# Mixer tail: branch projections moved ahead of the output products, with a per-branch PSUM bank table and new waits

A Trainium2 kernel in raw Bass, reviewed for correctness before it was run.

## The reference

~~~python
import math
import jax, jax.numpy as jnp
from jax import lax
import numpy as np
D_MODEL = 1024
BATCH = 1
SEQ = 256
DEPTH = 2
D_CONV = 256
CONV_WIDTH = 3
D_SSM = 256
SSM_GROUP = 16
N_SSM_GROUPS = D_SSM // SSM_GROUP
SSM_STATE = 64
DT_MIN = 1e-3
DT_MAX = 1e-1
N_Q_HEADS = 8
N_KV_HEADS = 2
HEAD_DIM = 64
D_ATTN = N_Q_HEADS * HEAD_DIM
D_KV = N_KV_HEADS * HEAD_DIM
WINDOW = 128
BLOCK = 128
N_BRANCH = 3
D_FF = 2816
ALPHA = (2 * DEPTH) ** 0.25
BETA = (8 * DEPTH) ** -0.25
LN_EPS = 1e-5
D_IN = 3 * D_CONV + D_SSM + D_ATTN + 2 * D_KV + N_BRANCH * D_MODEL
kernel_name = 'hybrid_gated_conv_s5_swa_macaron_deepnorm'
def layer_norm(x, g, b):
    xf = x.astype(jnp.float32)
    mu = jnp.mean(xf, axis=-1, keepdims=True)
    var = jnp.mean(jnp.square(xf - mu), axis=-1, keepdims=True)
    y = (xf - mu) * lax.rsqrt(var + LN_EPS)
    return (y * g.astype(jnp.float32) + b.astype(jnp.float32)).astype(x.dtype)
def swiglu(x, w_gate, w_up, w_down):
    return (jax.nn.silu(x @ w_gate) * (x @ w_up)) @ w_down
def short_conv_mixer(b_gate, c_gate, h, conv_w, conv_b):
    z = c_gate * h
    kern = conv_w[:, None, :].astype(z.dtype)
    y = lax.conv_general_dilated(z, kern, window_strides=(1,), padding=[(CONV_WIDTH - 1, 0)],
                                 dimension_numbers=('NWC', 'WIO', 'NWC'), feature_group_count=D_CONV)
    return b_gate * (y + conv_b)
def s5_mixer(u, a_re, a_im, log_dt, b_re, b_im, c_re, c_im, d_skip, w_glu):
    f32 = jnp.float32
    bsz, s, _ = u.shape
    uf = u.astype(f32).reshape(bsz, s, N_SSM_GROUPS, SSM_GROUP)
    lr = a_re.astype(f32)
    li = a_im.astype(f32)
    dt = jnp.exp(log_dt.astype(f32))[:, None]
    mag = jnp.exp(lr * dt)
    ang = li * dt
    abar_re = mag * jnp.cos(ang)
    abar_im = mag * jnp.sin(ang)
    nr = abar_re - 1.0
    ni = abar_im
    den = lr * lr + li * li
    coef_re = (nr * lr + ni * li) / den
    coef_im = (ni * lr - nr * li) / den
    br = b_re.astype(f32)
    bi = b_im.astype(f32)
    bbar_re = coef_re[..., None] * br - coef_im[..., None] * bi
    bbar_im = coef_re[..., None] * bi + coef_im[..., None] * br
    bu_re = jnp.einsum('bsgc,gpc->bsgp', uf, bbar_re)
    bu_im = jnp.einsum('bsgc,gpc->bsgp', uf, bbar_im)
    aa_re = jnp.broadcast_to(abar_re, bu_re.shape)
    aa_im = jnp.broadcast_to(abar_im, bu_im.shape)
    def combine(e1, e2):
        a1r, a1i, b1r, b1i = e1
        a2r, a2i, b2r, b2i = e2
        return (a2r * a1r - a2i * a1i,
                a2r * a1i + a2i * a1r,
                a2r * b1r - a2i * b1i + b2r,
                a2r * b1i + a2i * b1r + b2i)
    _, _, xs_re, xs_im = lax.associative_scan(combine, (aa_re, aa_im, bu_re, bu_im), axis=1)
    y = (jnp.einsum('bsgp,gcp->bsgc', xs_re, c_re.astype(f32))
         - jnp.einsum('bsgp,gcp->bsgc', xs_im, c_im.astype(f32)))
    y = y + d_skip.astype(f32).reshape(N_SSM_GROUPS, SSM_GROUP) * uf
    y = jax.nn.gelu(y.reshape(bsz, s, D_SSM))
    y = y * jax.nn.sigmoid(y @ w_glu.astype(f32))
    return y.astype(u.dtype)
def sliding_window_attention(q, k, v, sinks):
    f32 = jnp.float32
    bsz, s, _ = q.shape
    nb = s // BLOCK
    grp = N_Q_HEADS // N_KV_HEADS
    qb = q.astype(f32).reshape(bsz, nb, BLOCK, N_KV_HEADS, grp, HEAD_DIM) * (HEAD_DIM ** -0.5)
    kb = k.astype(f32).reshape(bsz, nb, BLOCK, N_KV_HEADS, HEAD_DIM)
    vb = v.astype(f32).reshape(bsz, nb, BLOCK, N_KV_HEADS, HEAD_DIM)
    pad = ((0, 0), (1, 0), (0, 0), (0, 0), (0, 0))
    kk = jnp.concatenate([jnp.pad(kb, pad)[:, :-1], kb], axis=2)
    vv = jnp.concatenate([jnp.pad(vb, pad)[:, :-1], vb], axis=2)
    scores = jnp.einsum('bnqhgd,bnkhd->bnhgqk', qb, kk)
    qpos = jnp.arange(BLOCK)[:, None] + BLOCK
    kpos = jnp.arange(2 * BLOCK)[None, :]
    diff = qpos - kpos
    band = (diff >= 0) & (diff < WINDOW)
    has_prev = (jnp.arange(nb) > 0)[:, None, None] | (kpos >= BLOCK)[None]
    mask = band[None] & has_prev
    scores = jnp.where(mask[None, :, None, None], scores, -jnp.inf)
    sink = sinks.astype(f32).reshape(N_KV_HEADS, grp)[None, None, :, :, None, None]
    m = jnp.maximum(jnp.max(scores, axis=-1, keepdims=True), sink)
    p = jnp.exp(scores - m)
    probs = p / (jnp.sum(p, axis=-1, keepdims=True) + jnp.exp(sink - m))
    out = jnp.einsum('bnhgqk,bnkhd->bnqhgd', probs, vv)
    return out.reshape(bsz, s, D_ATTN).astype(q.dtype)
def hybrid_mixer(x, w_in, conv_w, conv_b, ssm_a_re, ssm_a_im, ssm_log_dt, ssm_b_re, ssm_b_im,
                 ssm_c_re, ssm_c_im, ssm_d, ssm_w_glu, attn_sinks, w_br_conv, w_br_ssm, w_br_attn, w_out):
    bsz, s, _ = x.shape
    proj = x @ w_in
    widths = [D_CONV, D_CONV, D_CONV, D_SSM, D_ATTN, D_KV, D_KV]
    offs = [int(o) for o in np.cumsum(widths)]
    b_g, c_g, h, u, q, k, v, gates = jnp.split(proj, offs, axis=-1)
    y_conv = short_conv_mixer(b_g, c_g, h, conv_w, conv_b) @ w_br_conv
    y_ssm = s5_mixer(u, ssm_a_re, ssm_a_im, ssm_log_dt, ssm_b_re, ssm_b_im,
                     ssm_c_re, ssm_c_im, ssm_d, ssm_w_glu) @ w_br_ssm
    y_attn = sliding_window_attention(q, k, v, attn_sinks) @ w_br_attn
    g = jax.nn.sigmoid(gates).reshape(bsz, s, N_BRANCH, D_MODEL)
    merged = g[:, :, 0] * y_conv + g[:, :, 1] * y_ssm + g[:, :, 2] * y_attn
    return merged @ w_out
def setup_inputs(seed: int = 0) -> dict:
    key = jax.random.key(seed)
    ks = jax.random.split(key, 32)
    L = DEPTH
    def nrm(k, shape, scale):
        return jax.random.normal(k, shape, jnp.float32) * scale
    def gain(k):
        return 1.0 + nrm(k, (L, D_MODEL), 0.01)
    n_idx = jnp.arange(SSM_STATE, dtype=jnp.float32)
    return {
        'x': nrm(ks[0], (BATCH, SEQ, D_MODEL), 1.0),
        'ffn1_w_gate': nrm(ks[1], (L, D_MODEL, D_FF), D_MODEL ** -0.5),
        'ffn1_w_up': nrm(ks[2], (L, D_MODEL, D_FF), D_MODEL ** -0.5),
        'ffn1_w_down': nrm(ks[3], (L, D_FF, D_MODEL), BETA * D_FF ** -0.5),
        'ln1_g': gain(ks[4]),
        'ln1_b': nrm(ks[5], (L, D_MODEL), 0.01),
        'w_in': nrm(ks[6], (L, D_MODEL, D_IN), D_MODEL ** -0.5),
        'conv_w': nrm(ks[7], (L, CONV_WIDTH, D_CONV), CONV_WIDTH ** -0.5),
        'conv_b': nrm(ks[8], (L, D_CONV), 0.01),
        'ssm_a_re': -0.5 + nrm(ks[9], (L, N_SSM_GROUPS, SSM_STATE), 0.01),
        'ssm_a_im': jnp.pi * n_idx + nrm(ks[10], (L, N_SSM_GROUPS, SSM_STATE), 0.01),
        'ssm_log_dt': jax.random.uniform(ks[11], (L, N_SSM_GROUPS), jnp.float32,
                                         math.log(DT_MIN), math.log(DT_MAX)),
        'ssm_b_re': nrm(ks[12], (L, N_SSM_GROUPS, SSM_STATE, SSM_GROUP), (2 * SSM_GROUP) ** -0.5),
        'ssm_b_im': nrm(ks[13], (L, N_SSM_GROUPS, SSM_STATE, SSM_GROUP), (2 * SSM_GROUP) ** -0.5),
        'ssm_c_re': nrm(ks[14], (L, N_SSM_GROUPS, SSM_GROUP, SSM_STATE), SSM_STATE ** -0.5),
        'ssm_c_im': nrm(ks[15], (L, N_SSM_GROUPS, SSM_GROUP, SSM_STATE), SSM_STATE ** -0.5),
        'ssm_d': nrm(ks[16], (L, D_SSM), 1.0),
        'ssm_w_glu': nrm(ks[17], (L, D_SSM, D_SSM), D_SSM ** -0.5),
        'attn_sinks': nrm(ks[18], (L, N_Q_HEADS), 0.5),
        'w_br_conv': nrm(ks[19], (L, D_CONV, D_MODEL), D_CONV ** -0.5),
        'w_br_ssm': nrm(ks[20], (L, D_SSM, D_MODEL), D_SSM ** -0.5),
        'w_br_attn': nrm(ks[21], (L, D_ATTN, D_MODEL), D_ATTN ** -0.5),
        'w_out': nrm(ks[22], (L, D_MODEL, D_MODEL), BETA * D_MODEL ** -0.5),
        'ln2_g': gain(ks[23]),
        'ln2_b': nrm(ks[24], (L, D_MODEL), 0.01),
        'ffn2_w_gate': nrm(ks[25], (L, D_MODEL, D_FF), D_MODEL ** -0.5),
        'ffn2_w_up': nrm(ks[26], (L, D_MODEL, D_FF), D_MODEL ** -0.5),
        'ffn2_w_down': nrm(ks[27], (L, D_FF, D_MODEL), BETA * D_FF ** -0.5),
        'ln3_g': gain(ks[28]),
        'ln3_b': nrm(ks[29], (L, D_MODEL), 0.01),
    }
def reference(x, ffn1_w_gate, ffn1_w_up, ffn1_w_down, ln1_g, ln1_b, w_in, conv_w, conv_b,
              ssm_a_re, ssm_a_im, ssm_log_dt, ssm_b_re, ssm_b_im, ssm_c_re, ssm_c_im, ssm_d,
              ssm_w_glu, attn_sinks, w_br_conv, w_br_ssm, w_br_attn, w_out, ln2_g, ln2_b,
              ffn2_w_gate, ffn2_w_up, ffn2_w_down, ln3_g, ln3_b):
    for l in range(DEPTH):
        x = layer_norm(ALPHA * x + 0.5 * swiglu(x, ffn1_w_gate[l], ffn1_w_up[l], ffn1_w_down[l]),
                       ln1_g[l], ln1_b[l])
        mix = hybrid_mixer(x, w_in[l], conv_w[l], conv_b[l], ssm_a_re[l], ssm_a_im[l], ssm_log_dt[l],
                           ssm_b_re[l], ssm_b_im[l], ssm_c_re[l], ssm_c_im[l], ssm_d[l], ssm_w_glu[l],
                           attn_sinks[l], w_br_conv[l], w_br_ssm[l], w_br_attn[l], w_out[l])
        x = layer_norm(ALPHA * x + mix, ln2_g[l], ln2_b[l])
        x = layer_norm(ALPHA * x + 0.5 * swiglu(x, ffn2_w_gate[l], ffn2_w_up[l], ffn2_w_down[l]),
                       ln3_g[l], ln3_b[l])
    return x
_drawn_inputs = setup_inputs
def setup_inputs(seed=0):
    import zlib
    import numpy as np
    out = dict(_drawn_inputs(seed))
    spreads = {}
    factors = {'ln1_g': 3.669,
     'ln1_b': 3.439,
     'conv_b': 29.411,
     'ssm_a_re': 64.0,
     'ssm_a_im': 60.688,
     'ssm_log_dt': 62.656,
     'ssm_b_re': 64.0,
     'ssm_b_im': 64.0,
     'ssm_c_re': 64.0,
     'ssm_c_im': 64.0,
     'attn_sinks': 61.76,
     'ln2_g': 3.932,
     'ln2_b': 3.821,
     'ln3_g': 3.776,
     'ln3_b': 3.771}
    for name, (base, spread) in spreads.items():
        noise = np.random.default_rng([zlib.crc32(name.encode()), seed]).standard_normal(out[name].shape)
        drawn = base * np.exp(spread * noise) if base else spread * noise
        out[name] = __import__('jax').numpy.asarray(drawn.astype(out[name].dtype))
    for name, factor in factors.items():
        out[name] = (out[name] * factor).astype(out[name].dtype)
    return out
~~~

## The kernel before

This version passed the check below.

Parts that the change does not touch are left out, as marked.

~~~python
import math
from contextlib import ExitStack
import concourse.bass as bass
from concourse import mybir
F32 = mybir.dt.float32
F32R = mybir.dt.float32r
BF16 = mybir.dt.bfloat16
ALU = mybir.AluOpType
ACT = mybir.ActivationFunctionType
AX = mybir.AxisListType
P = 128
DEPTH, D, SEQ, DFF = 2, 1024, 256, 2816
KC = D // P
NT = SEQ // P
ALPHA = (2 * DEPTH) ** 0.25
EPS = 1e-5
SLOTS = 3
CHUNK = 2048
STEPS = DFF // 256
FFN_CHUNKS = 3 * STEPS
PROJ_CHUNKS = 19
MIX_CHUNKS = PROJ_CHUNKS + 8
LAYER_CHUNKS = 2 * FFN_CHUNKS + MIX_CHUNKS
MIX0 = FFN_CHUNKS
FFN0 = (0, FFN_CHUNKS + MIX_CHUNKS)
KV, QA, QB, UU, CC, HH, BB, GATE0 = range(8)
BRANCH = (19, 20, 22, 24)
OUT = (21, 23, 25, 26)
OFF_B, OFF_C, OFF_H, OFF_U, OFF_Q, OFF_K, OFF_G = 0, 256, 512, 768, 1024, 1536, 1792
HD, HEADS = 64, 8
STATE_TILES = 8
MASKED = -3.0e38
TWO_PI_A = 6.28125
TWO_PI_B = 1.934051513671875e-3
TWO_PI_C = 2 * 3.141592653589793 - TWO_PI_A - TWO_PI_B
ROUND = 1.5 * 2.0 ** 23
DMAS = [1] * LAYER_CHUNKS
for _k in (QA, QB):
    DMAS[MIX0 + _k] = 4
for _k in BRANCH:
    DMAS[MIX0 + _k] = 4
LANDED = [16 * sum(DMAS[_j] for _j in range(_k % SLOTS, _k + 1, SLOTS)) for _k in range(LAYER_CHUNKS)]
LANDED_LAYER = [16 * sum(DMAS[_s::SLOTS]) for _s in range(SLOTS)]
N_LN = 96
ROW_ARE, ROW_AIM, ROW_DT, ROW_CW, ROW_CB, ROW_D, N_SMALL = 0, 16, 32, 48, 60, 64, 68
POOL_LINKS, DVE_LINKS = 76, 42
class Events:
    def __init__(self, sem, layer, before=0, unit=1):
        self.sem, self.layer, self.before, self.unit = sem, layer, before, unit
    def at(self, l, n):
        return l * (self.layer * self.unit) + (n + self.before) * self.unit
class Chain:
    def __init__(self, layer):
        self.layer, self.n, self.base = layer, 0, 0
    def enter(self, l):
        self.before = self.n
        self.base = l * self.layer
    def leave(self):
        assert self.n - self.before == self.layer, (self.n - self.before, self.layer)
    def next(self):
        self.n += 1
        return self.base + self.n
def trunk(nc, x, ffn1_w_gate, ffn1_w_up, ffn1_w_down, ln1_g, ln1_b, w_in, conv_w, conv_b,
          ssm_a_re, ssm_a_im, ssm_log_dt, ssm_b_re, ssm_b_im, ssm_c_re, ssm_c_im, ssm_d,
          ssm_w_glu, attn_sinks, w_br_conv, w_br_ssm, w_br_attn, w_out, ln2_g, ln2_b,
          ffn2_w_gate, ffn2_w_up, ffn2_w_down, ln3_g, ln3_b, out):
    ctx = ExitStack()
    with ctx:
        def sb(name, shape, dt=F32):
            return ctx.enter_context(nc.sbuf_tensor(name, shape, dt))
        def overlay(first, second):
            size = [sum(4 * math.prod(shape[1:]) for _, shape, _ in s) for s in (first, second)]
            held, brief = (second, first) if size[1] >= size[0] else (first, second)
            with ExitStack() as own:
                over = [own.enter_context(nc.sbuf_tensor(*a)) for a in brief]
            kept = [sb(*a) for a in held]
            return over + kept if held is second else kept + over
        raw = [sb(f"raw{s}", [P, CHUNK]) for s in range(SLOTS)]
        w_hi = [sb(f"w_hi{s}", [P, CHUNK], F32R) for s in range(SLOTS)]
# ... lines 80 to 132 left out
        ps = ctx.enter_context(nc.psum_tensor("ps", [P, 8, 512], F32))
        acc = ps[:, 0:4, :].rearrange("p (t h) n -> p t h n", t=NT)
        def sem(name):
            return ctx.enter_context(nc.semaphore(name))
# ... lines 137 to 168 left out
        rot_made = Events(sem("rot_made"), 1)
        proj_read = Events(sem("proj_read"), PROJ_CHUNKS)
        scores_done = Events(sem("scores_done"), 2)
        s_made = Events(sem("s_made"), 2)
# ... lines 173 to 179 left out
        ya_hi = Events(sem("ya_hi"), 2)
        ya_lo = Events(sem("ya_lo"), 2)
        bu_done = Events(sem("bu_done"), 4)
        bu_made = Events(sem("bu_made"), 4)
# ... lines 184 to 193 left out
        ys_hi = Events(sem("ys_hi"), 1)
        ys_lo = Events(sem("ys_lo"), 1)
        cz_made = Events(sem("cz_made"), 1)
        yc_made = Events(sem("yc_made"), 1)
        yc_hi = Events(sem("yc_hi"), 1)
        yc_lo = Events(sem("yc_lo"), 1)
        br_read = Events(sem("br_read"), 12)
        sum_made = Events(sem("sum_made"), 4)
        sum_hi = Events(sem("sum_hi"), 4)
# ... lines 203 to 211 left out
        def _(sp):
# ... lines 213 to 215 left out
            def load(l, k, parts, slot=None):
                slot = k % SLOTS if slot is None else slot
                sp.wait_ge(lo_made.sem, lo_made.at(l, k - SLOTS + 1))
                sp.sem_inc(carried, 1)
# ... lines 220 to 262 left out
            with sp.Fori(0, DEPTH) as l:
# ... lines 264 to 278 left out
                for k, c0 in ((KV, OFF_K), (QA, None), (QB, None), (UU, OFF_U), (CC, OFF_C), (HH, OFF_H), (BB, OFF_B)):
                    load(l, MIX0 + k, q_columns(l, k - QA) if c0 is None else columns(w_in, l, c0))
                for g in range(12):
                    load(l, MIX0 + GATE0 + g, columns(w_in, l, OFF_G + 256 * g))
                    if g == 7:
                        sp.wait_ge(yc_made.sem, yc_made.at(l, 1))
                        sp.dma_start(w_glu[:, :, :], at_layer(ssm_w_glu, l).rearrange(
                            "(c p) n -> p c n", p=P)).then_inc(glu_landed.sem, 16)
                for k in range(PROJ_CHUNKS, MIX_CHUNKS):
                    if k in BRANCH:
                        load(l, MIX0 + k, branch_columns(l, BRANCH.index(k)))
                    else:
                        load(l, MIX0 + k, rows(w_out, l, 256 * OUT.index(k)))
                def norm2():
                    sp.wait_ge(sum_made.sem, sum_made.at(l, 4))
# ... lines 294 to 303 left out
        def _(pe):
# ... lines 305 to 317 left out
            def accumulate(slot, buf, start=False, stop=False, tiles=range(NT)):
                h, w = wide(w_hi[slot]), wide(w_lo[slot])
                for t in tiles:
                    for c in range(2):
                        tok = slice(t * P, t * P + P)
                        for left, right, first in ((rows_hi, h, True), (rows_hi, w, False), (rows_lo, h, False)):
                            for n in range(2):
                                last = mm(acc[:, t, n, :], left[:, buf, c, tok], right[:, c, n * 512:n * 512 + 512],
                                          start=start and first and c == 0, stop=stop and left is rows_lo and c == 1,
                                          skip_group_check=True)
                return last
# ... lines 329 to 384 left out
            with pe.Fori(0, DEPTH) as l:
                ffn(l, 0, 0)
                norm_transposes(l, 0)
                def chunk(k):
                    take(l, MIX0 + k)
                    if k >= 2:
                        pe.wait_ge(proj_read.sem, proj_read.at(l, k - 1))
                    if k != KV:
                        project((MIX0 + k) % SLOTS, 4 + k % 2)
# ... lines 394 to 416 left out
                def output_states(q):
# ... lines 418 to 420 left out
                    for t in range(2 * q, 2 * q + 2):
                        for ri in range(2):
                            last = mm(ps[:, 2, ct * SEQ:ct * SEQ + SEQ], cTz[:, t, ri, :], sw[:, ri, t % 2, :],
                                      start=t % 4 == 0 and ri == 0, stop=t % 4 == 3 and ri == 1)
                    last.then_inc(c_done.sem, 1)
                def transpose_probs(S, parts, g0, first):
                    for g in range(parts):
# ... lines 428 to 430 left out
                        for n in range(4):
                            i = 4 * g + n
                            src = S[:, i // 2, (i % 2) * P:(i % 2) * P + P] if parts == 4 else S[:, i, :]
                            last = nc.tensor.transpose(ps[:, b, n * P:n * P + P], src, ident[:, :])
                        last.then_inc(pT_done.sem, 1)
                def attend(blk):
                    pe.wait_ge(pT_made.sem, pT_made.at(l, 4 if blk else 6))
                    for m in range(4):
                        terms = [(j, kb) for j in range(2) for kb in range(blk + 1)]
                        for n, (j, kb) in enumerate(terms):
                            head = m + 4 * j
                            i = 2 * head + kb if blk else head
                            last = mm(ps[:, 3, m * P:m * P + P], vz[:, kb, j, :], probsT[:, i, :],
                                      start=n == 0, stop=n == len(terms) - 1)
# ... lines 445 to 458 left out
                chunk(UU)
                pe.wait_ge(proj_read.sem, proj_read.at(l, QB + 1))
                pe.wait_ge(bcT_made.sem, bcT_made.at(l, 1))
                for head in range(HEADS):
# ... lines 463 to 466 left out
                    last = mm(ps[:, 6 + head // 4, (head % 4) * P:(head % 4) * P + P],
                              qT[:, head % 4, 0:P], kz[:, head // 4, 0:P], start=True, stop=True)
                last.then_inc(scores_done.sem, 1)
                chunk(CC)
                chunk(HH)
                pe.wait_ge(s_made.sem, s_made.at(l, 2))
                input_states(0)
                chunk(BB)
                chunk(7)
                input_states(1)
                chunk(8)
                output_states(0)
                chunk(9)
                input_states(2)
                pe.wait_ge(probs_made.sem, probs_made.at(l, 1))
                transpose_probs(S1, 4, 0, 0)
                chunk(10)
                output_states(1)
                attend(1)
                chunk(11)
                input_states(3)
                pe.wait_ge(probs_made.sem, probs_made.at(l, 2))
                transpose_probs(S0, 2, 4, 16)
                chunk(12)
                output_states(2)
                pe.wait_ge(ya_lo.sem, ya_lo.at(l, 1))
                attend(0)
                chunk(13)
                chunk(14)
                output_states(3)
                chunk(15)
                pe.wait_ge(gelu_made.sem, gelu_made.at(l, 1))
                pe.wait_ge(glu_landed.sem, glu_landed.at(l, 1))
                for co in range(2):
                    for c in range(2):
                        last = mm(ps[:, 0, co * SEQ:co * SEQ + SEQ], w_glu[:, c, co * P:co * P + P], sw[:, 0, c, :],
                                  start=c == 0, stop=c == 1)
                last.then_inc(glu_done.sem, 1)
                chunk(16)
                chunk(17)
                chunk(18)
                def branch(j):
                    k = MIX0 + BRANCH[j]
                    take(l, k)
                    h, w = cols(w_hi[k % SLOTS]), cols(w_lo[k % SLOTS])
                    for b, (y, kc, yc) in enumerate(((y_cs, (0, 1), 0), (y_cs, (2, 3), 0), (y_attn, (4, 5, 6, 7), 4))):
                        if j == 0:
                            pe.wait_ge((yc_lo, ys_lo, ya_lo)[b].sem, (yc_lo, ys_lo, ya_lo)[b].at(l, 2 if b == 2 else 1))
                        else:
                            pe.wait_ge(br_read.sem, br_read.at(l, 3 * (j - 1) + b + 1))
                        for m in range(2):
                            o = ps[:, 4 + b, m * SEQ:m * SEQ + SEQ]
                            n = slice(m * P, m * P + P)
                            for c in kc:
                                mm(o, h[:, c, n], y[:, c - yc, 0, :], start=c == kc[0], stop=False)
                                mm(o, h[:, c, n], y[:, c - yc, 1, :], start=False, stop=False)
                                last = mm(o, w[:, c, n], y[:, c - yc, 0, :], start=False, stop=c == kc[-1])
                    last.then_inc(used.sem, 1)
                def output(j, tiles=range(NT)):
                    k = MIX0 + OUT[j]
                    take(l, k)
                    pe.wait_ge(sum_lo.sem, sum_lo.at(l, j + 1))
                    return accumulate(k % SLOTS, j % 2, start=j == 0, stop=j == 3, tiles=tiles)
                pe.wait_ge(proj_read.sem, proj_read.at(l, PROJ_CHUNKS))
                branch(0)
                branch(1)
                output(0).then_inc(used.sem, 1)
                branch(2)
                output(1).then_inc(used.sem, 1)
                branch(3)
                output(2, (0,))
                output(3, (0,)).then_inc(acc_done.sem, 1)
                output(2, (1,)).then_inc(used.sem, 1)
                both_done(output(3, (1,)))
                norm_transposes(l, 1)
                open_acc(l, 2 * NT)
                ffn(l, 1, 2)
                norm_transposes(l, 2)
                open_acc(l, 3 * NT)
        @block.scalar
        def _(sc_):
            act_ = nc.scalar.activation
            def split(l, k, slot=None, land=None):
                s = k % SLOTS if slot is None else slot
                n = LANDED[k] if land is None else land
                sc_.wait_ge(landed[s], l * LANDED_LAYER[s] + n)
                sc_.wait_ge(used.sem, used.at(l, k - SLOTS + 1))
                nc.scalar.copy(w_hi[s][:, :], raw[s][:, :]).then_inc(hi_made.sem, 1)
            def silu(l, n, k):
                sc_.wait_ge(used.sem, used.at(l, k + 1))
                act_(act[:, :, :], ps[:, 4, :].rearrange("p (m t) -> p m t", m=2), ACT.Silu).then_inc(silu_made.sem, 1)
            def hidden_hi(l, n, k, buf=0):
                sc_.wait_ge(h_made.sem, h_made.at(l, n))
                sc_.wait_ge(used.sem, used.at(l, k + 1))
                nc.scalar.copy(rows_hi[:, buf], hid[:, :, :]).then_inc(h_hi.sem, 1)
            def ffn(l, f, ahead):
                k0, s0 = FFN0[f], f * STEPS
                if not ahead:
                    split(l, k0)
                    split(l, k0 + 1)
                split(l, k0 + 2)
                silu(l, 1, k0)
                split(l, k0 + 3)
                def step(i, last):
                    hidden_hi(l, s0 + i, k0 + i * 3 - 2)
                    split(l, k0 + i * 3 + 1, 1, LANDED[k0 + 1] + i * 16)
                    silu(l, i + 1, k0 + i * 3 - 1)
                    split(l, k0 + i * 3 + 2, 2, LANDED[k0 + 2] + i * 16)
                    if not last:
                        split(l, k0 + i * 3 + 3, 0, LANDED[k0] + i * 16 + 16)
                with sc_.Fori(1, STEPS - 1) as i:
                    step(i, False)
                step(STEPS - 1, True)
                hidden_hi(l, s0 + STEPS, k0 + FFN_CHUNKS - 3, 1)
            def x_split(l, n, t):
                sc_.wait_ge(xTf_act.sem, xTf_act.at(l, n))
                tok = slice(t * P, t * P + P)
# ... lines 584 to 620 left out
            with sc_.Fori(0, DEPTH) as l:
# ... lines 622 to 627 left out
                def read(k, dst):
                    sc_.wait_ge(used.sem, used.at(l, MIX0 + k + 1))
                    nc.scalar.copy(dst, bank(k).rearrange("p (m t) -> p m t", m=2)).then_inc(proj_read.sem, 1)
                def gate(k):
                    sc_.wait_ge(used.sem, used.at(l, MIX0 + k + 1))
                    g = k - GATE0
                    act_(gates[:, g // 4, 2 * (g % 4):2 * (g % 4) + 2, :], bank(k).rearrange("p (m t) -> p m t", m=2),
                         ACT.Sigmoid).then_inc(proj_read.sem, 1)
                def states(q):
                    sc_.wait_ge(bu_done.sem, bu_done.at(l, q + 1))
# ... lines 638 to 657 left out
                nc.scalar.copy(vz[:, :, 0, 0:HD], v[:, :, 0:HD])
                nc.scalar.copy(vz[:, :, 1, HD:P], v[:, :, HD:P]).then_inc(proj_read.sem, 1)
                split(l, MIX0 + 3)
                sc_.wait_ge(bcT_done.sem, bcT_done.at(l, 1))
# ... lines 662 to 696 left out
                states(1)
                gate(8)
                split(l, MIX0 + 11)
                gate(9)
                split(l, MIX0 + 12)
                probs_out(0, 4)
                states(2)
                gate(10)
                split(l, MIX0 + 13)
                attn_hi(1, 1)
                gate(11)
                split(l, MIX0 + 14)
                probs_out(4, 2)
                gate(12)
                split(l, MIX0 + 15)
                states(3)
                attn_hi(2, 0)
                gate(13)
                split(l, MIX0 + 16)
                sc_.wait_ge(yc_made.sem, yc_made.at(l, 1))
                nc.scalar.copy(y_cs[:, 0:2, 0, :], cv_h[:, :, :]).then_inc(yc_hi.sem, 1)
                gate(14)
                split(l, MIX0 + 17)
                sc_.wait_ge(yd_made.sem, yd_made.at(l, 1))
                act_(sw[:, 0], td[:, 0], ACT.Gelu_apprx_tanh).then_inc(gelu_made.sem, 1)
                gate(15)
                split(l, MIX0 + 18)
                sc_.wait_ge(glu_done.sem, glu_done.at(l, 1))
                act_(td[:, 0], ps[:, 0, :].rearrange("p (m t) -> p m t", m=2), ACT.Sigmoid).then_inc(glu_sig.sem, 1)
                gate(16)
                split(l, MIX0 + 19)
                sc_.wait_ge(ys_made.sem, ys_made.at(l, 1))
                nc.scalar.copy(y_cs[:, 2:4, 0, :], td[:, 1]).then_inc(ys_hi.sem, 1)
                gate(17)
                split(l, MIX0 + 20)
                gate(18)
                split(l, MIX0 + 21)
                def sum_hi_(j):
                    sc_.wait_ge(sum_made.sem, sum_made.at(l, j + 1))
                    if j >= 2:
                        sc_.wait_ge(used.sem, used.at(l, MIX0 + OUT[j - 2] + 1))
                    nc.scalar.copy(rows_hi[:, j % 2], hid[:, :, :]).then_inc(sum_hi.sem, 1)
                split(l, MIX0 + 22)
                sum_hi_(0)
                split(l, MIX0 + 23)
                sum_hi_(1)
                split(l, MIX0 + 24)
                split(l, MIX0 + 25)
                sum_hi_(2)
                split(l, MIX0 + 26)
                split(l, FFN0[1])
                sum_hi_(3)
                split(l, FFN0[1] + 1)
                norm(l, 0, 1)
                ffn(l, 1, True)
                norm(l, 0, 2)
        @block.gpsimd
        def _(pool):
            links = Chain(POOL_LINKS)
            tt, ts, memset = nc.gpsimd.tensor_tensor, nc.gpsimd.tensor_scalar, nc.gpsimd.memset
            for tile in (ident[:, :], mask[:, :], zero_b[:, :], kz[:, :, :], vz[:, :, :, :],
                         cTz[:, :, :, :], cv_z[:, :, :]):
                memset(tile, 0.0).then_inc(pool_chain, 1)
                pool.wait_ge(pool_chain, links.next())
            memset(mhalf[:, :], -0.5).then_inc(pool_chain, 1)
            pool.wait_ge(pool_chain, links.next())
            nc.gpsimd.affine_select(out=ident[:, :], in_=ident[:, :], compare_op=ALU.not_equal, fill=1.0,
                                    base=0, pattern=[[-1, P]], channel_multiplier=1).then_inc(pool_chain, 1)
            pool.wait_ge(pool_chain, links.next())
            nc.gpsimd.affine_select(out=mask[:, :], in_=mask[:, :], compare_op=ALU.is_ge, fill=MASKED,
                                    base=-1, pattern=[[1, 2 * P]], channel_multiplier=-1).then_inc(pool_chain, 1)
            pool.wait_ge(pool_chain, links.next())
            nc.gpsimd.affine_select(out=mask[:, :], in_=mask[:, :], compare_op=ALU.is_ge, fill=MASKED,
                                    base=P, pattern=[[-1, 2 * P]], channel_multiplier=1).then_inc(pool_chain, 1)
            pool.wait_ge(pool_chain, links.next())
            pool.sem_inc(consts_made, 1)
            pool.wait_ge(x_landed, 16)
            memset(alpha[:, :], ALPHA).then_inc(pool_chain, 1)
            pool.wait_ge(pool_chain, links.next())
            for t in range(NT):
                nc.gpsimd.tensor_scalar(ax[:, t, :], res[:, t, :], ALPHA, None, ALU.mult).then_inc(ax_made.sem, 1)
            lr, li = smallT[:, ROW_ARE:ROW_ARE + 16], smallT[:, ROW_AIM:ROW_AIM + 16]
            mag, cos, sin, coef_r, coef_i, norm2 = (stat[:, n].rearrange("p l t -> p (l t)") for n in range(6))
            pool.wait_ge(state_act, 1)
            tt(sc[:, 1, :], lr, sc[:, 0, :], ALU.mult).then_inc(state_pool, 1)
            tt(sc[:, 4, :], li, sc[:, 0, :], ALU.mult).then_inc(pool_chain, 1)
            pool.wait_ge(pool_chain, links.next())
            ts(sc[:, 5, :], sc[:, 4, :], 1.0 / (2 * 3.141592653589793), ROUND, ALU.mult, ALU.add).then_inc(pool_chain, 1)
            pool.wait_ge(pool_chain, links.next())
            ts(sc[:, 5, :], sc[:, 5, :], ROUND, None, ALU.subtract).then_inc(pool_chain, 1)
            pool.wait_ge(pool_chain, links.next())
            for part in (TWO_PI_A, TWO_PI_B, TWO_PI_C):
                ts(sc[:, 6, :], sc[:, 5, :], -part, None, ALU.mult).then_inc(pool_chain, 1)
                pool.wait_ge(pool_chain, links.next())
                tt(sc[:, 4, :], sc[:, 4, :], sc[:, 6, :], ALU.add).then_inc(pool_chain, 1)
                pool.wait_ge(pool_chain, links.next())
            ts(sc[:, 2, :], sc[:, 4, :], 3.1415925, -3.1415925, ALU.min, ALU.max).then_inc(state_pool, 1)
            pool.wait_ge(state_act, 4)
            tt(sc[:, 5, :], sc[:, 3, :], sc[:, 3, :], ALU.mult).then_inc(pool_chain, 1)
# ... lines 796 to 831 left out
            with pool.Fori(0, DEPTH) as l:
# ... lines 833 to 877 left out
                def normalise(S, blk, n):
                    tt(S[:, :, :], S[:, :, :], rden[:, blk, :].rearrange("p (h o) -> p h o", o=1)
                       .to_broadcast([P, HEADS, n]), ALU.mult).then_inc(probs_made.sem, 1)
                pool.wait_ge(proj_read.sem, proj_read.at(l, HH + 1))
                tt(cv_z[:, :, 2:SEQ + 2], cv_c[:, :, :], cv_h[:, :, :], ALU.mult).then_inc(cz_made.sem, 1)
                turn_in(0)
# ... lines 884 to 896 left out
        def _(dve):
# ... lines 898 to 902 left out
            def rest(l, k, slot=None):
                s = k % SLOTS if slot is None else slot
                dve.wait_ge(hi_made.sem, hi_made.at(l, k + 1))
                tt(w_lo[s][:, :], raw[s][:, :], f32(w_hi[s][:, :]), ALU.subtract).then_inc(lo_made.sem, 1)
# ... lines 907 to 941 left out
            def norm(l, norm_, k, scale):
                def normalised(t):
                    if t:
                        dve.wait_ge(used.sem, used.at(l, k + 1))
                    else:
                        dve.wait_ge(acc_done.sem, acc_done.at(l, norm_ + 1))
                    dve.wait_ge(ax_made.sem, ax_made.at(l, norm_ * NT + t + 1 - NT))
# ... lines 949 to 983 left out
            with dve.Fori(0, DEPTH) as l:
# ... lines 985 to 1022 left out
                ffn(l, 0, True, input_matrices)
                rest(l, MIX0)
                norm(l, 0, MIX0 - 1, 0.5)
                rest(l, MIX0 + 1)
                def turn_in(q):
                    tl = slice(2 * q, 2 * q + 2)
                    if not q:
                        dve.wait_ge(rot_made.sem, rot_made.at(l, 1))
                    dve.wait_ge(bu_made.sem, bu_made.at(l, q + 1))
                    tt(td[:, 0], bu[:, :, 0, :], rot_c[:, tl, :], ALU.mult)
                    tt(td[:, 1], bu[:, :, 1, :], rot_s[:, tl, :], ALU.mult).then_inc(dve_chain, 1)
                    dve.wait_ge(dve_chain, links.next())
                    if q:
                        dve.wait_ge(c_done.sem, c_done.at(l, q))
                    tt(sw[:, 0], td[:, 0], td[:, 1], ALU.add).then_inc(dve_chain, 1)
                    dve.wait_ge(dve_chain, links.next())
                def scan(q):
                    dve.wait_ge(wim_made.sem, wim_made.at(l, q + 1))
                    for ri in range(2):
                        for t in range(2):
                            last = nc.vector.tensor_tensor_scan(
                                bu[:, t, ri, :], st_cur[:, 0, 2 * q + t:2 * q + t + 1].to_broadcast([P, SEQ]),
                                sw[:, ri, t, :], 0.0, ALU.mult, ALU.add)
                    last.then_inc(z_made.sem, 1)
                def turn_out(q):
                    tl = slice(2 * q, 2 * q + 2)
                    dve.wait_ge(z_made.sem, z_made.at(l, q + 1))
                    tt(td[:, 0], bu[:, :, 0, :], rot_c[:, tl, :], ALU.mult)
                    tt(td[:, 1], bu[:, :, 1, :], rot_s[:, tl, :], ALU.mult).then_inc(dve_chain, 1)
                    dve.wait_ge(dve_chain, links.next())
                    tt(sw[:, 0], td[:, 0], td[:, 1], ALU.subtract).then_inc(xre_made.sem, 1)
                def scaled_scores(S, n, bank, keys):
                    dve.wait_ge(scores_done.sem, scores_done.at(l, n))
                    k = keys.stop - keys.start
                    band = mask[:, keys].rearrange("p (o k) -> p o k", o=1).to_broadcast([P, HEADS, k])
                    src = ps[:, bank:bank + HEADS * k // 512, :].rearrange("p b (h k) -> p (b h) k", k=k)
                    stt(S[:, :, :], src, HD ** -0.5, band, ALU.mult, ALU.add).then_inc(s_made.sem, 1)
                def attn_rest(n, blk):
                    dve.wait_ge(ya_hi.sem, ya_hi.at(l, n))
                    tok = slice(blk * P, blk * P + P)
                    tt(y_attn[:, :, 1, tok], ps[:, 3, :].rearrange("p (m q) -> p m q", m=4),
                       f32(y_attn[:, :, 0, tok]), ALU.subtract).then_inc(ya_lo.sem, 1)
                def branch_sum(j):
                    dve.wait_ge(used.sem, used.at(l, MIX0 + BRANCH[j] + 1))
                    if j:
                        dve.wait_ge(sum_lo.sem, sum_lo.at(l, j))
                    g = gates[:, :, 2 * j:2 * j + 2, :]
                    y = [ps[:, 4 + b, :].rearrange("p (m t) -> p m t", m=2) for b in range(3)]
                    tt(hid[:, :, :], g[:, 0], y[0], ALU.mult).then_inc(br_read.sem, 1)
                    tt(act[:, :, :], g[:, 1], y[1], ALU.mult).then_inc(br_read.sem, 1)
                    dve.wait_ge(br_read.sem, br_read.at(l, 3 * j + 2))
                    tt(hid[:, :, :], hid[:, :, :], act[:, :, :], ALU.add).then_inc(dve_chain, 1)
                    dve.wait_ge(dve_chain, links.next())
                    tt(act[:, :, :], g[:, 2], y[2], ALU.mult).then_inc(br_read.sem, 1)
                    dve.wait_ge(br_read.sem, br_read.at(l, 3 * j + 3))
                    tt(hid[:, :, :], hid[:, :, :], act[:, :, :], ALU.add).then_inc(sum_made.sem, 1)
                def sum_rest(j):
                    dve.wait_ge(sum_hi.sem, sum_hi.at(l, j + 1))
                    tt(rows_lo[:, j % 2], hid[:, :, :], f32(rows_hi[:, j % 2]), ALU.subtract).then_inc(sum_lo.sem, 1)
                def lo(k):
                    rest(l, MIX0 + k)
                for k in range(2, 6):
                    lo(k)
                scaled_scores(S1, 1, 0, slice(0, 2 * P))
                scaled_scores(S0, 2, 6, slice(P, 2 * P))
                dve.wait_ge(s_made.sem, s_made.at(l, 2))
                nc.vector.tensor_reduce(mx[:, 1, :], S1[:, :, :], AX.X, ALU.max)
                lo(6)
                nc.vector.tensor_reduce(mx[:, 0, :], S0[:, :, :], AX.X, ALU.max).then_inc(dve_chain, 1)
                dve.wait_ge(dve_chain, links.next())
                both = sinks[:, :].rearrange("p (o h) -> p o h", o=1).to_broadcast([P, 2, HEADS])
                tt(mx[:, :, :], mx[:, :, :], both, ALU.max).then_inc(dve_chain, 1)
                dve.wait_ge(dve_chain, links.next())
                ts(negm[:, :, :], mx[:, :, :], -1.0, None, ALU.mult).then_inc(dve_chain, 1)
                dve.wait_ge(dve_chain, links.next())
                tt(esink[:, :, :], both, negm[:, :, :], ALU.add).then_inc(negm_made.sem, 1)
                lo(7)
                lo(8)
                turn_in(0)
                scan(0)
                turn_out(0)
                dve.wait_ge(exp_made.sem, exp_made.at(l, 1))
                tt(psum_p[:, :, :], psum_p[:, :, :], esink[:, :, :], ALU.add).then_inc(dve_chain, 1)
                dve.wait_ge(dve_chain, links.next())
                nc.vector.reciprocal(rden[:, :, :], psum_p[:, :, :]).then_inc(rden_made.sem, 1)
                lo(9)
                lo(10)
                turn_in(1)
                scan(1)
                lo(11)
                turn_out(1)
                dve.wait_ge(cz_made.sem, cz_made.at(l, 1))
                dve.wait_ge(proj_read.sem, proj_read.at(l, BB + 1))
                for c in range(2):
                    y = cv_c[:, c, :]
                    ts(y, cv_z[:, c, 0:SEQ], cw_cur[:, 0, c:c + 1], cb_cur[:, c:c + 1], ALU.mult, ALU.add).then_inc(dve_chain, 1)
                    dve.wait_ge(dve_chain, links.next())
                    for w in (1, 2):
                        stt(y, cv_z[:, c, w:w + SEQ], cw_cur[:, w, c:c + 1], y, ALU.mult, ALU.add).then_inc(dve_chain, 1)
                        dve.wait_ge(dve_chain, links.next())
                tt(cv_h[:, :, :], cv_c[:, :, :], cv_b[:, :, :], ALU.mult).then_inc(yc_made.sem, 1)
                lo(12)
                turn_in(2)
                scan(2)
                lo(13)
                turn_out(2)
                attn_rest(1, 1)
                lo(14)
                turn_in(3)
                scan(3)
                lo(15)
                turn_out(3)
                attn_rest(2, 0)
                lo(16)
                dve.wait_ge(yc_hi.sem, yc_hi.at(l, 1))
                tt(y_cs[:, 0:2, 1, :], cv_h[:, :, :], f32(y_cs[:, 0:2, 0, :]), ALU.subtract).then_inc(yc_lo.sem, 1)
                dve.wait_ge(c_done.sem, c_done.at(l, 4))
                for c in range(2):
                    last = stt(td[:, 0, c, :], uT[:, c, :], d_cur[:, c:c + 1], ps[:, 2, c * SEQ:c * SEQ + SEQ],
                               ALU.mult, ALU.add)
                last.then_inc(yd_made.sem, 1)
                lo(17)
                lo(18)
                dve.wait_ge(glu_sig.sem, glu_sig.at(l, 1))
                tt(td[:, 1], sw[:, 0], td[:, 0], ALU.mult).then_inc(ys_made.sem, 1)
                lo(19)
                dve.wait_ge(ys_hi.sem, ys_hi.at(l, 1))
                tt(y_cs[:, 2:4, 1, :], td[:, 1], f32(y_cs[:, 2:4, 0, :]), ALU.subtract).then_inc(ys_lo.sem, 1)
                lo(20)
                lo(21)
                dve.wait_ge(proj_read.sem, proj_read.at(l, PROJ_CHUNKS))
                branch_sum(0)
                lo(22)
                sum_rest(0)
                lo(23)
                branch_sum(1)
                sum_rest(1)
                lo(24)
                lo(25)
                branch_sum(2)
                sum_rest(2)
                lo(26)
                branch_sum(3)
                rest(l, FFN0[1])
                sum_rest(3)
                norm(l, 1, FFN0[1] - 1, 1.0)
                rest(l, FFN0[1] + 1)
                ffn(l, 1, True)
                norm(l, 2, LAYER_CHUNKS - 1, 0.5)
                links.leave()
_INPUTS = ["x", "ffn1_w_gate", "ffn1_w_up", "ffn1_w_down", "ln1_g", "ln1_b", "w_in", "conv_w", "conv_b",
           "ssm_a_re", "ssm_a_im", "ssm_log_dt", "ssm_b_re", "ssm_b_im", "ssm_c_re", "ssm_c_im", "ssm_d",
           "ssm_w_glu", "attn_sinks", "w_br_conv", "w_br_ssm", "w_br_attn", "w_out", "ln2_g", "ln2_b",
           "ffn2_w_gate", "ffn2_w_up", "ffn2_w_down", "ln3_g", "ln3_b"]
def kernel(**inputs):
    import numpy as np
    import concourse.bacc as bacc
    from concourse.bass_utils import run_bass_kernel_spmd
    nc = bacc.Bacc("TRN2", target_bir_lowering=False, num_devices=1)
    arrays, args = {}, []
    for name in _INPUTS:
        a = np.ascontiguousarray(inputs[name])
        arrays[f"in_{name}"] = a
        args.append(nc.dram_tensor(f"in_{name}", a.shape, mybir.dt.from_np(a.dtype), kind="ExternalInput").ap())
    args.append(nc.dram_tensor("out", (1, SEQ, D), F32, kind="ExternalOutput").ap())
    trunk(nc, *args)
    return run_bass_kernel_spmd(nc, [arrays], core_ids=[0]).results[0]["out"]
~~~

## The change

The change lets the tensor engine run three branch products before the first output product, so that it no longer idles while the vector engine merges the gated branches. A table, `BRANCH_BANKS`, spreads the branch results over banks 0-2 and 4-7. The accumulator banks 0-2 are borrowed for branch 0 until `output(0)` needs them. The weight chunks are renumbered to the new order, and the scalar and vector queues are rearranged so that splits and sums follow it. Each branch waits only for the reads that free its own banks.

~~~diff
--- before.py
+++ after.py
@@ -23,10 +23,11 @@
 LAYER_CHUNKS = 2 * FFN_CHUNKS + MIX_CHUNKS
 MIX0 = FFN_CHUNKS
 FFN0 = (0, FFN_CHUNKS + MIX_CHUNKS)
 KV, QA, QB, UU, CC, HH, BB, GATE0 = range(8)
-BRANCH = (19, 20, 22, 24)
-OUT = (21, 23, 25, 26)
+BRANCH = (19, 20, 21, 23)
+OUT = (22, 24, 25, 26)
+BRANCH_BANKS = ((0, 1, 2), (4, 5, 6), (7, 4, 5), (4, 5, 6))
 OFF_B, OFF_C, OFF_H, OFF_U, OFF_Q, OFF_K, OFF_G = 0, 256, 512, 768, 1024, 1536, 1792
 HD, HEADS = 64, 8
 STATE_TILES = 8
 MASKED = -3.0e38
@@ -510,13 +511,18 @@
                     take(l, k)
                     h, w = cols(w_hi[k % SLOTS]), cols(w_lo[k % SLOTS])
                     for b, (y, kc, yc) in enumerate(((y_cs, (0, 1), 0), (y_cs, (2, 3), 0), (y_attn, (4, 5, 6, 7), 4))):
                         if j == 0:
-                            pe.wait_ge((yc_lo, ys_lo, ya_lo)[b].sem, (yc_lo, ys_lo, ya_lo)[b].at(l, 2 if b == 2 else 1))
-                        else:
-                            pe.wait_ge(br_read.sem, br_read.at(l, 3 * (j - 1) + b + 1))
+                            y_lo = (yc_lo, ys_lo, ya_lo)[b]
+                            pe.wait_ge(y_lo.sem, y_lo.at(l, 2 if b == 2 else 1))
+                        elif j == 1 and b < 2:
+                            pe.wait_ge(proj_read.sem, proj_read.at(l, PROJ_CHUNKS))
+                        elif j == 2 and b:
+                            pe.wait_ge(br_read.sem, br_read.at(l, 3 + b))
+                        elif j == 3:
+                            pe.wait_ge(br_read.sem, br_read.at(l, 6 + max(b, 1) + 1))
                         for m in range(2):
-                            o = ps[:, 4 + b, m * SEQ:m * SEQ + SEQ]
+                            o = ps[:, BRANCH_BANKS[j][b], m * SEQ:m * SEQ + SEQ]
                             n = slice(m * P, m * P + P)
                             for c in kc:
                                 mm(o, h[:, c, n], y[:, c - yc, 0, :], start=c == kc[0], stop=False)
                                 mm(o, h[:, c, n], y[:, c - yc, 1, :], start=False, stop=False)
@@ -526,15 +532,15 @@
                     k = MIX0 + OUT[j]
                     take(l, k)
                     pe.wait_ge(sum_lo.sem, sum_lo.at(l, j + 1))
                     return accumulate(k % SLOTS, j % 2, start=j == 0, stop=j == 3, tiles=tiles)
-                pe.wait_ge(proj_read.sem, proj_read.at(l, PROJ_CHUNKS))
                 branch(0)
                 branch(1)
+                branch(2)
+                pe.wait_ge(br_read.sem, br_read.at(l, 3))
                 output(0).then_inc(used.sem, 1)
-                branch(2)
+                branch(3)
                 output(1).then_inc(used.sem, 1)
-                branch(3)
                 output(2, (0,))
                 output(3, (0,)).then_inc(acc_done.sem, 1)
                 output(2, (1,)).then_inc(used.sem, 1)
                 both_done(output(3, (1,)))
@@ -740,13 +746,13 @@
                 sum_hi_(0)
                 split(l, MIX0 + 23)
                 sum_hi_(1)
                 split(l, MIX0 + 24)
+                sum_hi_(2)
                 split(l, MIX0 + 25)
-                sum_hi_(2)
                 split(l, MIX0 + 26)
+                sum_hi_(3)
                 split(l, FFN0[1])
-                sum_hi_(3)
                 split(l, FFN0[1] + 1)
                 norm(l, 0, 1)
                 ffn(l, 1, True)
                 norm(l, 0, 2)
@@ -1066,9 +1072,9 @@
                     dve.wait_ge(used.sem, used.at(l, MIX0 + BRANCH[j] + 1))
                     if j:
                         dve.wait_ge(sum_lo.sem, sum_lo.at(l, j))
                     g = gates[:, :, 2 * j:2 * j + 2, :]
-                    y = [ps[:, 4 + b, :].rearrange("p (m t) -> p m t", m=2) for b in range(3)]
+                    y = [ps[:, b, :].rearrange("p (m t) -> p m t", m=2) for b in BRANCH_BANKS[j]]
                     tt(hid[:, :, :], g[:, 0], y[0], ALU.mult).then_inc(br_read.sem, 1)
                     tt(act[:, :, :], g[:, 1], y[1], ALU.mult).then_inc(br_read.sem, 1)
                     dve.wait_ge(br_read.sem, br_read.at(l, 3 * j + 2))
                     tt(hid[:, :, :], hid[:, :, :], act[:, :, :], ALU.add).then_inc(dve_chain, 1)
@@ -1153,19 +1159,19 @@
                 dve.wait_ge(proj_read.sem, proj_read.at(l, PROJ_CHUNKS))
                 branch_sum(0)
                 lo(22)
                 sum_rest(0)
+                branch_sum(1)
                 lo(23)
-                branch_sum(1)
                 sum_rest(1)
+                branch_sum(2)
                 lo(24)
+                sum_rest(2)
                 lo(25)
-                branch_sum(2)
-                sum_rest(2)
+                branch_sum(3)
                 lo(26)
-                branch_sum(3)
+                sum_rest(3)
                 rest(l, FFN0[1])
-                sum_rest(3)
                 norm(l, 1, FFN0[1] - 1, 1.0)
                 rest(l, FFN0[1] + 1)
                 ffn(l, 1, True)
                 norm(l, 2, LAYER_CHUNKS - 1, 0.5)
~~~

## The check

The check is the build for the chip, then a run in the instruction-level simulator with its race detector on. The run must end, and the outputs must be finite and agree with the reference within bounds. The ways it can end:

A. it passes
B. a data race: two accesses to the same memory (SBUF, PSUM or DRAM) that nothing orders, a PSUM bank conflict among them
C. a semaphore race: a wait that different increments can meet, or an increment or clear that is not ordered with a wait and can change what the wait sees
D. deadlock or hang: instructions wait on each other for ever, whether the build finds the cycle, the simulator stops, or the run times out
E. NaN or inf turns up in an output or on the way
F. wrong values: finite, but they differ from the reference by more than the check allows
G. a read of memory that was never written or still holds another tile's data, or an access out of bounds
H. the build refuses the kernel: no space, an operand or instruction that the hardware rules do not allow, or a check of the builder such as low-precision accumulation
I. the chip stops the program with an error

## The review, before the run

**Chunk order.** PE now takes 19, 20, 21, 22, 23, 24, 25, 26: branches 0-2, output 0, branch 3, outputs 1-3. `BRANCH` and `OUT` list the same order. `DMAS`, `LANDED` and SP's choice between `branch_columns` and `rows` all derive from them. Each chunk still raises `used` once. Safe.

**Banks 0-2, branch 0.**
- Bank 0 last held the GLU product, which ACT reads before `glu_sig`. The `yc_lo` wait alone does not cover that read.
- Chunk 19 does cover it: DVE runs `lo(19)` after `dve.wait_ge(glu_sig.sem, ...)`, and `take` of chunk 19 follows `lo(19)`.
- Bank 2's last read is the `yd_made` op, earlier in the same DVE queue. Bank 1's earlier contents were evacuated well before that point.
- `output(0)` overwrites banks 0-2 only after `br_read.at(l, 3)`, which is all three reads of `branch_sum(0)`. Bank 3 is covered by `ya_lo`. Safe.

**Banks 4-6, branch 1.** Banks 4 and 5 wait for `proj_read` at 19, so every projection has been read. Bank 6 held scores or transposes, which are finished before `attend` and `ya_lo`. Safe.

**Banks 7, 4, 5, branch 2.** Bank 4 waits for 3+1=4 and bank 5 for 3+2=5, matching the first two reads of `branch_sum(1)`. Safe.

**Banks 4, 5, 6, branch 3.** This deserves the least trust. `branch_sum(2)` reads its banks in the order (7, 4, 5), so `br_read` 7 frees bank 7, 8 frees bank 4 and 9 frees bank 5. The wait is `br_read.at(l, 6 + max(b, 1) + 1)`:
- b=0 waits for 8 and writes bank 4. Correct.
- b=1 waits for 8 and writes bank 5. It needs 9.
- b=2 waits for 9 and writes bank 6, which was already free at 6.

On DVE, the op that raises 8 is followed by a wait, the add into `hid`, a `dve_chain` wait, and only then `tt(act[:, :, :], g[:, 2], y[2], ALU.mult)`, which reads bank 5. PE may already have passed its wait for 8 and be writing bank 5 with b=1.

Other edges do not close this. `take` of chunk 23 needs `lo(23)`, which DVE issues before `branch_sum(2)`. `output(0)` needs only `lo(22)`, `sum_lo` 1 and `br_read` 3. The wait for 9 at b=2 comes after b=1's matmuls in PE's queue. So a PE write and a DVE read of bank 5 are unordered, in both layers.

The Trainium skill's PSUM page says a TensorE write and a VectorE read of one bank and quadrant at the same time is a collision that the hardware does not arbitrate. If PE goes first, branch 2's attention term is replaced by branch 3's SSM term. In time, `output(0)`'s 24 matmuls of 512 columns may let DVE finish first, but that is luck and not an order.

**Deadlock.** The new queues were walked.
- ACT's `sum_hi_(2)` needs chunk 22 done, and `output(0)` needs only `lo(22)`, `sum_lo` 1 and `br_read` 3.
- `sum_hi_(3)` needs `output(1)`, hence `lo(24)` and `sum_lo` 2, both earlier.
- `lo(26)` after `branch_sum(3)` needs `split(26)`, which needs chunk 23 done.
- No cycle.

**SBUF reuse.** `hid` is rewritten only after `sum_lo` j. `rows_hi` waits for the output two steps earlier, and `rows_lo` inherits that order through `sum_hi`. Safe.

**Counts.** `br_read` gains 12 per layer, `sum_made` and `sum_lo` 4 each; all match their `Events`. The removed DVE and ACT order changes no `dve_chain` count.

**Shapes and numerics.** `y` is still three [128, 2, 256] views, one bank each. Every first matmul still has `start`. The arithmetic is unchanged.

Chances: A 8%, B 84%, C 1%, D 2%, E 0.5%, F 3%, G 0.5%, H 0.5%, I 0.5%.

Forecast: B

## The result

The version failed with a data race.

~~~text
PsumBankConflict: PSUM bank conflict (core 0): PE WRITE(ps) and the earlier DVE READ(ps) both use PSUM bank 5, partitions 0-31, and nothing orders them: the earlier instruction is DVE instruction #203 and engine PE is only synchronized with DVE instructions through #201. Two engines may not access one 2048-byte PSUM bank within the same 32-partition quadrant at the same time, reads included and whether or not their bytes overlap (here partitions 0-127 on DVE and 0-127 on PE): the bank is one single-ported RAM per partition and the hardware does not arbitrate. On trn2 the NEFF runs to completion and NRT reports TRAINIUM_NC_ERROR_TYPE_PSUM_COLLISION (NRT_EXEC_COMPLETED_WITH_ERR, code 1004), a colliding read can return corrupted data and a colliding Activation or DVE write is mostly dropped; measured for every pairing of a PE write, an Activation read or write and a DVE read or write in one block, clean across quadrants and across banks. Order the two with a semaphore wait, or put them on different banks. (neuron-cc's scheduler fences such pairs, in a pass concourse does not run; Tile serializes the accesses to each PSUM bank.)
Prior Instruction I-4865 : DVE TensorTensor wait:S[dve_chain]>=R[DVE_tmp_4862] out=[dt.float32@act_set:[[512, 128], [1, 512]]] in=[dt.float32@gates_set+5120:[[6144, 128], [1, 512]], dt.float32@ps_set+2560:[[4096, 128], [1, 512]]] op=AluOpType.mult  update:S[br_read]++1
Current Instruction I-2502 :  PE Matmult wait:S[br_read]>=R[PE_tmp_2486] out=[dt.float32@ps_set+2560:[[4096, 128], [1, 256]]] in=[dt.float32r@y_cs_set+1024:[[2048, 128], [1, 256]], dt.float32r@w_hi2_set+512:[[2048, 128], [1, 128]]] start_tensor_calc=True stop_tensor_calc=False tile_size=(128, 128) tile_position=(0, 0) 
~~~

## The repair

A later version passed the same check. Against the failing version:

~~~diff
--- before.py
+++ after.py
@@ -513,19 +513,19 @@
                     for b, (y, kc, yc) in enumerate(((y_cs, (0, 1), 0), (y_cs, (2, 3), 0), (y_attn, (4, 5, 6, 7), 4))):
                         if j == 0:
                             y_lo = (yc_lo, ys_lo, ya_lo)[b]
                             pe.wait_ge(y_lo.sem, y_lo.at(l, 2 if b == 2 else 1))
                         elif j == 1 and b < 2:
                             pe.wait_ge(proj_read.sem, proj_read.at(l, PROJ_CHUNKS))
                         elif j == 2 and b:
                             pe.wait_ge(br_read.sem, br_read.at(l, 3 + b))
                         elif j == 3:
-                            pe.wait_ge(br_read.sem, br_read.at(l, 6 + max(b, 1) + 1))
+                            pe.wait_ge(br_read.sem, br_read.at(l, 8 if b == 0 else 9))
                         for m in range(2):
                             o = ps[:, BRANCH_BANKS[j][b], m * SEQ:m * SEQ + SEQ]
                             n = slice(m * P, m * P + P)
                             for c in kc:
                                 mm(o, h[:, c, n], y[:, c - yc, 0, :], start=c == kc[0], stop=False)
                                 mm(o, h[:, c, n], y[:, c - yc, 1, :], start=False, stop=False)
                                 last = mm(o, w[:, c, n], y[:, c - yc, 0, :], start=False, stop=c == kc[-1])
                     last.then_inc(used.sem, 1)
                 def output(j, tiles=range(NT)):
~~~

## Why

The fault is in the wait of branch 3 on PE:

`pe.wait_ge(br_read.sem, br_read.at(l, 6 + max(b, 1) + 1))`

The bank table sets the values it should have. Branch 2 uses banks 7, 4, 5 and branch 3 uses banks 4, 5, 6. `branch_sum` raises `br_read` once per bank read, in table order, three times per branch. So `branch_sum(2)` raises it to 7 after reading bank 7, to 8 after bank 4 and to 9 after bank 5, plus 12 per earlier layer.

| b | bank written | last DVE reader reaches | wait in the code |
|---|---|---|---|
| 0 | 4 | 8 | 8 |
| 1 | 5 | 9 | 8 |
| 2 | 6 | 6 | 9 |

Only b=1 is short. Bank 6 waits longer than it must, which does no harm.

The message names these two accesses. The DVE instruction reads `ps_set+2560`, which is 5 × 512, so bank 5. It also reads `gates_set+5120`, which is 2 × 2048 + 4 × 256: the third gate at tile 2j = 4, so j = 2. It is `tt(act[:, :, :], g[:, 2], y[2], ALU.mult)` in `branch_sum(2)`, and it carries the third `br_read` increment.

The PE instruction writes the same offset. It reads `y_cs_set+1024`, chunk 2 of `y_cs`, so b=1 with `kc` starting at 2. Its weights are in `w_hi2`, which fits branch 3 (chunk 33 + 23 = 56, and 56 mod 3 is 2) and branch 1 (chunk 53, also slot 2). It waits on `br_read`, where branch 1's b=1 waits on `proj_read`, so this is branch 3. `start_tensor_calc=True` and the bank's base offset make it the first matmul of m=0.

The tool says PE is synchronized with DVE "only" through #201 while the reader is #203. That fits the code. The multiply that raises 8 is followed by the add into `hid`, then by the multiply that reads bank 5. Both run after the increment PE waited for.

No other edge covers the pair. `lo(23)`, which `take` of chunk 23 rests on, precedes `branch_sum(2)` in DVE order. `output(0)` rests on `sum_lo` 1 and `br_read` 3. The wait for 9 at b=2 comes after b=1's matmuls in PE order.

In the version before, every branch used banks 4, 5, 6, so the wait `3 * (j - 1) + b + 1` matched bank to read. The staggered table moved bank 5 from second to third place in branch 2.

The repair changes that one line to `br_read.at(l, 8 if b == 0 else 9)`. For b=0 and b=2 the values are as before; for b=1 the wait rises from 8 to 9. The increment to 9 hangs on the very instruction that reads bank 5, so PE's first write there now follows that read. That is a cure and not a silenced check. Nothing else differs, and the repaired version passed, so the other bank moves and the queue reordering did not need changing to pass.

The message does not say in which layer trip the pair was found, nor print the value waited for; 8 and 20 follow from the code. In the simulated order the DVE read came earlier than the PE write, so the run does not show a wrong value. What the outputs would have been is not settled.

## On a chip

Yes, if the two overlap in time: the Trainium skill's PSUM page says a TensorE write and a VectorE access in one bank and quadrant are not arbitrated, the run ends with status 1004, and colliding reads mostly return wrong data. From the code, if PE wrote bank 5 wholly before the read, branch 3's SSM term would stand in for branch 2's attention term. No chip run is shown, so whether the timing would bring either about is open.

## The review in hindsight

The review was right, and named the line, the bank and both instructions that the tool reported. The deciding step was to write out the order in which `branch_sum(2)` reads "(7, 4, 5)", give each bank its count, and set the wait against it for every b: "b=1 waits for 8 and writes bank 5. It needs 9." It then tried the other edges (`lo(23)`, `output(0)`, the b=2 wait) and found none that closes the gap.

There is one real weakness, in places that turned out safe. "Bank 1's earlier contents were evacuated well before that point" quotes no wait, and no sentence says why bank 7 is free for branch 2. For the S0 scores in bank 7, `pe.wait_ge(s_made.sem, s_made.at(l, 2))` is printed and could have been named. The remark that the race occurs "in both layers" follows from the code; the tool shows a single pair.

## What to carry to other kernels

When a change gives successive stages different PSUM banks, write a small table: for each bank, the count its last reader reaches, and the count the next writer waits for. A formula in the loop index that fitted a fixed bank order need not fit a rotated one, and a `max` or an offset in it should be evaluated for every index. An increment from one read says nothing of later reads in the same queue, so the wait must reach at least the increment carried by the last read of that very bank, unless another edge orders the two. A run in which the read happened to come first does not make the pair ordered.
